# A change to a kernel

A Trainium2 kernel in raw Bass. Each change is traced through the code before it is run; then its result is given, and at the end why.

## The inputs

From the reference program:

~~~python
D_MODEL = 1024
BATCH = 1
SEQ = 512
DEPTH = 2
N_MIXERS = 2
EPS = 1e-6
NEG_INF = -1e30
HG_HEADS = 8
HG_DK = 128
HG_DV = D_MODEL // HG_HEADS
HG_CHUNK = 64
NSA_HEADS = 16
NSA_KV = 4
NSA_GROUP = NSA_HEADS // NSA_KV
NSA_HD = D_MODEL // NSA_HEADS
CMP_LEN = 32
CMP_STRIDE = 16
SEL_LEN = 64
SEL_TOPK = 16
WINDOW = 512
Q_BLOCK = 32
FORCED_SCORE = 1e4
D_FF = 2816
CONV_W = 3
DEPTH_2 = 1
D_MIX = D_MODEL
ATT_WIDTH = D_MIX // 2
POOL_WIDTH = D_MIX - ATT_WIDTH
HEAD_DIM = 64
N_HEADS = ATT_WIDTH // HEAD_DIM
IDX_HEADS = 4
IDX_DIM = 64
IDX_ROPE_DIM = 32
INDEX_TOPK = 256
POOL_WINDOWS = (2, 4, 8, 16)
N_POOL_GROUPS = len(POOL_WINDOWS)
POOL_CH = POOL_WIDTH // N_POOL_GROUPS
ROPE_THETA = 10000.0
NORM_EPS = 1e-6
Q_BLOCK_2 = 128
IN_SPLITS = (ATT_WIDTH, ATT_WIDTH, ATT_WIDTH, IDX_HEADS * IDX_DIM, IDX_DIM, IDX_HEADS, POOL_WIDTH)
IN_COLS = sum(IN_SPLITS)
_drawn_inputs = setup_inputs
def setup_inputs(seed=0):
    out = dict(first_inputs(seed))
    for name, value in second_inputs(seed + 1).items():
        if name != "x":
            out[name + "_2"] = value
    return out
def setup_inputs(seed=0):
    import zlib
    import numpy as np
    out = dict(_drawn_inputs(seed))
    spreads = {}
    factors = {'norm_mix': 4.153,
     'norm_ffn': 4.608,
     'hg_gnorm': 6.855,
     'nsa_cmp_pe': 4.018,
     'ffn_conv_b': 6.146,
     'ffn1_norm_2': 4.722,
     'mix_norm_2': 4.058,
     'q_norm_2': 8.0,
     'k_norm_2': 8.0,
     'ffn2_norm_2': 7.487,
     'pool_scale_2': 2.713}
    for name, (base, spread) in spreads.items():
        noise = np.random.default_rng([zlib.crc32(name.encode()), seed]).standard_normal(out[name].shape)
        drawn = base * np.exp(spread * noise) if base else spread * noise
        out[name] = __import__('jax').numpy.asarray(drawn.astype(out[name].dtype))
    for name, factor in factors.items():
        out[name] = (out[name] * factor).astype(out[name].dtype)
    return out
~~~

## The kernel

This version passes the check below. Parts that the changes do not touch are left out, as marked.

~~~python
import numpy as np
import concourse.bass as bass
import concourse.mybir as mybir
F32 = mybir.dt.float32
F32R = mybir.dt.float32r
I32 = mybir.dt.int32
ALU = mybir.AluOpType
ACT = mybir.ActivationFunctionType
AX = mybir.AxisListType
P = 128
S = 512
D = 1024
# ... lines 13 to 28 left out
    cols, at = [], {}
    def put(name, a):
        a = np.asarray(a, np.float32).reshape(P, -1)
        at[name] = (sum(c.shape[1] for c in cols), a.shape[1])
# ... lines 33 to 69 left out
    def at(self, key):
        if not self.table:
            return self.sem, 1
        return self.sem, self.table[self.name, key]
# ... lines 74 to 76 left out
    def wait_ge(self, sem, value):
        if self.passed.get(sem.name, 0) < value:
            self.e.wait_ge(sem, value)
            self.passed[sem.name] = value
# ... lines 81 to 88 left out
w_low mod_unit_added mod_ready small_vec vec_copied x_new scaled h_low dve_evac hg_placed hg_query hg_state head_scaled
# ... lines 90 to 101 left out
class Kernel:
# ... lines 103 to 131 left out
    def memory(self):
# ... lines 133 to 167 left out
        at = ar + 81920 + 5 * 512
# ... lines 169 to 185 left out
        at = [self.m_at]
# ... lines 187 to 230 left out
        place = {n: ar + 45056 + 8192 * j for j, n in enumerate(("t1", "t2", "t3", "t4"))}
        self.feat = {n: sb(f"feat_{n}", [P, 4, 2, 256], F32R, at=at) for n, at in place.items()}
        self.feat_raw = {n: sb(f"feat_raw_{n}", [P, 4, 2, 256], at=at) for n, at in place.items()}
        self.ring_hi = [sb(f"ring_hi{j}", [P, 2, S], F32R, at=place[n]) for j, n in enumerate(("t1", "t3"))]
        self.ring_lo = [sb(f"ring_lo{j}", [P, 2, S], F32R, at=place[n] + 4096) for j, n in enumerate(("t1", "t3"))]
# ... lines 236 to 265 left out
        io, at, used = self.io, {}, [0] * 4
# ... lines 267 to 283 left out
    def plan(self):
        io, self.unit = self.io, {}
        self.units, self.loads, self.load_at, self.slot, self.slot_before, self.raw_before = [], [], {}, [], [], []
        raw_held, split_held, turn = {}, {}, {"raw": 0, "split": 0}
        self.blocks = {}
        self.mod_b = self.v["ada_b"].rearrange("p (l a k) -> p l a k", l=2, a=6)
        def load(key, pieces, slot=None):
            if slot is None:
                slot, turn["raw"] = turn["raw"], (turn["raw"] + 1) % RAW
# ... lines 293 to 296 left out
        def unit(width, fast=None, slots=SPL):
# ... lines 298 to 318 left out
        def ffn(tag, gate_w, up_w, down_w):
            for g in range(PLAIN_GROUPS if tag in FAST else UP_GROUPS):
                pieces = both(gate_w, up_w, 2 * g)
                group((tag, g), lambda u, pieces=pieces: pieces(pairs_of(tag)[u]))
            if tag in FAST:
                for g in range(PLAIN_GROUPS, UP_GROUPS):
                    for name, w, k in (("a11", gate_w, 0), ("a12", gate_w, 1), ("a21", up_w, 0), ("a22", up_w, 1)):
                        self.blocks[tag, g, name] = w[512 * k:512 * k + 512, 256 * g:256 * g + 256].rearrange("(kk p) c -> p kk c", p=P)
                    for name in ("a11", "third", "a12", "a22", "chain"):
# ... lines 328 to 338 left out
        for kt in range(KD):
# ... lines 340 to 369 left out
            return self.loads[self.load_at[u]][1]
        return fast_slot(fast[1], WEIGHTS_IN.get(fast[2], PRODUCTS[fast[2]][0]))
    def raw(self, u):
        return self.w_raw[self.raw_slot(u)]
    def hi(self, u):
        return self.w_hi[self.slot[u]]
    def lo(self, u):
        return self.w_lo[self.slot[u]]
    def moving(self, feature, kt):
        if feature.startswith("t"):
            return self.feat[feature][:, kt, 0, :], self.feat[feature][:, kt, 1, :]
        kt, tok = kt + 4 * (feature[1] == "2"), slice(256 * (feature[2] == "2"), 256 * (feature[2] == "2") + 256)
        return self.h_hi[:, kt, tok], self.h_lo[:, kt, tok]
    def cb_of(self, tag, j):
        return self.gate_buf[:, j, :] if tag in FAST else self.cb[j][:, :]
    def half(self, t, width):
        if width > 512:
            return t[:, 0:width]
        return t[:, :].rearrange("p (a b) -> p a b", a=2)[:, :, 0:width]
MODS_HG, MODS_A = 40, 72
MODS_BESIDE_Q = 16
def mod_signal(m):
    return m % 4 if m < MODS_BESIDE_Q or MODS_HG <= m < MODS_A else m % 2
def mod_buffer(K, m):
    if m >= MODS_A:
        return K.m_acc[:, 2 + m % 2, :]
    if m < MODS_BESIDE_Q:
        return (K.m_raw[0][:, :], K.m_raw[1][:, :], K.m_acc[:, 2, :], K.m_acc[:, 3, :])[m % 4]
    return (K.m_raw[0][:, :], K.m_raw[1][:, :], K.m_acc[:, 4, :], K.w_raw[RAW][:, :])[mod_signal(m)]
def mods_beside(tag, n):
    if tag == "ffn_a":
        turn = n - 1 - (n > UP_GROUPS)
        return range(MODS_HG + 2 * turn, MODS_HG + 2 * turn + 2) if n != UP_GROUPS and 0 <= turn < (MODS_A - MODS_HG) // 2 else ()
    return range(MODS_A + n, MODS_A + n + 1) if tag == "ffn_b" and n < KD else ()
MOD_BESIDE = [(0, 2, 0), (0, 3, 1), (0, 4, 2), (0, 5, 3), (1, 0, 0), (1, 1, 0), (1, 2, 1), (1, 3, 2), (1, 4, 3), (1, 5, 4)]
POOL_SQUARES = ("hg", "ffn_a", "nsa")
HALVES = (1, 0)
PLAIN = {"ffn_b": "ffn_c", "ffn_c": "dsa_in", "dsa": "ffn_d"}
# ... lines 408 to 414 stand in the diff
            "p2": ("a12", "b21", "X"), "p4": ("a22", "t4", "Z"), "p3": ("s4", "b22", "Y")}
OPENING = ("p5", "p1", "p7", "p6")
WEIGHTS_IN = {"p5": "chain", "p6": "chain", "p3": "chain", "p7": "third"}
OPENS_WITH = {"chain": "a21", "third": "a11"}
LAST_READ = {"chain": "p3", "third": "p7", "a11": "p1", "a12": "p2", "a22": "p4"}
ADDED = {"p6": "a11", "p3": "a12"}
# ... lines 421 to 427 stand in the diff
    return up_banks(tag, g)["XYZW".index(role)]
def halves_of(tag):
    return (0, 1) if tag in ("ffn_c", "ffn_d") else HALVES
def pairs_of(h_tag):
    return (2, 3, 0, 1) if h_tag in ("ffn_c", "ffn_d") else (0, 1, 2, 3)
def up_banks(tag, g):
    first = 4 * ((g + (tag in ("ffn_c", "ffn_d"))) % 2)
    return range(first, first + 4)
OUT_PAIRS = {"hg": (0, 1, 2, 3), "nsa": (0, 1, 2, 3), "dsa": (2, 3, 0, 1)}
DSA_GROUPS = (("index", 1536, 324), ("k", 512, 512), ("q", 0, 512), ("u", 1860, 512), ("v", 1024, 512))
INDEX, KEYS, QUERIES, POOLED, VALUES = range(5)
DSA_LOW_BY_POOL = (7, 8, 9, 14, 18, 19)
TOP_K_ROUNDS = {5: 2, 6: 2, 7: 1, 8: 3, 9: 3, 10: 3, 11: 3, 12: 2, 13: 1, 14: 3, 15: 3, 16: 4, 17: 3}
def w_low(K, u):
    return K["w_low_pool" if u - K.unit["dsa", 0] in DSA_LOW_BY_POOL else "w_low"].at(u)
def norm_order(tag):
    return [4 * half + n for half in halves_of(tag) for n in range(4)]
def norm_bank(tag):
    return 4
def raw_free(K, e, key, before):
    if type(key) is tuple and key[1] == PLAIN_GROUPS:
        e.wait_ge(*K["unit_multiplied"].at(K.unit[key[0], 0] - 1))
    if type(before) is tuple:
        tag, g, name = before
        e.wait_ge(*K["w_low"].at(K.unit[tag, g, LAST_READ[name]]))
        for product, added in ADDED.items():
            if added == name:
                e.wait_ge(*K["pool_sum"].at((tag, g, PRODUCTS[product][0])))
    elif before is not None:
        e.wait_ge(*w_low(K, before))
def sync_program(K):
    nc, sp = K.nc, K.sp
    def weights(n):
        key, slot, pieces = K.loads[n]
        raw_free(K, sp, key, K.raw_before[n])
        for kk, cols, src in pieces:
            if kk is None:
                to = K.w_raw[slot][:, cols]
# ... lines 466 to 563 left out
    at = FIRST_SUMS_AT + KD * part + j
# ... lines 565 to 574 left out
def tensor_hgrn_first(K):
    pe, mm, u0 = K.pe, K.nc.tensor.matmul, K.unit["hg", "f"]
    for kt in range(KD):
# ... lines 578 to 581 left out
        if last:
            pe.wait_ge(*w_low(K, u))
# ... lines 584 to 590 left out
        else:
# ... lines 592 to 605 left out
            pe.wait_ge(*w_low(K, u))
# ... lines 607 to 613 left out
    for n in range(FIRST_TILES, KD):
        u = u0 + KD + n - FIRST_TILES
        hi, lo = K.hi(u), K.lo(u)
        pe.wait_ge(*w_low(K, u))
        for kt in range(KD):
# ... lines 619 to 650 left out
    for kt in norm_order(tag)[first:]:
# ... lines 652 to 662 left out
def tensor_unit_products(K, tag, u, items, done=None, midway=None):
    n = 0
    for at, (out, lhsT, rhs, start, stop) in enumerate(items):
# ... lines 666 to 678 left out
def feature_items(K, u, banks, moving=None, count=KD, by_bank=False, first=0):
# ... lines 680 to 684 left out
        kt, c, out = 2 * u[1] + kk, kk * 512 + n * P, K.ps[:, banks[n], :]
# ... lines 686 to 688 left out
def token_items(K, u, banks, width, by_bank=False, features=None, count=KD):
# ... lines 690 to 694 left out
        kt, w = 2 * u[1] + kk, slice(kk * 512, kk * 512 + width)
# ... lines 696 to 699 left out
def hid_items(K, u, n, banks, by_token, by_bank=False):
# ... lines 701 to 714 left out
def tensor_first_unit(K, h_tag, u0, banks, width=None):
    hi, lo = K.hi(u0), K.lo(u0)
    K.pe.wait_ge(*K["w_low"].at(u0))
    for kt in range(2):
# ... lines 719 to 734 left out
def tensor_group(K, h_tag, u0, banks, width=None, beside=None, tag=None, midway=None, first=False):
    pairs = pairs_of(h_tag)
    for u in range(4):
# ... lines 738 to 743 left out
        K.pe.wait_ge(*w_low(K, u0 + u))
        at = (u0 + u, pairs[u])
# ... lines 746 to 766 left out
def tensor_hgrn_beside(K, i):
    pe, (n, gi, u) = K.pe, beside_levels(i)
    at, banks, before = K.unit["hg", n, gi] + u, range(4, 8), beside_levels(i - 1) if i else ("q", 1, 3)
    pe.wait_ge(*K["w_low"].at(at))
    items = token_items(K, (at, u), banks, 512, by_bank=u == 3) if n == "v" else feature_items(K, (at, u), banks, by_bank=u == 3)
    for index, (out, lhsT, rhs, start, stop) in enumerate(items):
        if u == 0 and index < 12 and index % 3 == 0:
            evac_wait(K, pe, ("hg", before[0], 4 * before[1] + index // 3))
        ins = K.nc.tensor.matmul(out, lhsT, rhs, start=start, stop=stop)
        if u == 3 and index % 6 == 5 and index < 23:
            ins.then_inc(*K["feature_sum"].up((("hg_in", n, gi), index // 6)))
# ... lines 778 to 877 left out
        for after, fn in ((2, turn), (3, carry), (5, square_sum), (4, output)):
# ... lines 879 to 891 left out
    tile, at = K.decay_at[m] if m else (K.proj[:, 8:16, :].rearrange("p h t -> p (h t)"), 0)
# ... lines 893 to 906 left out
def tensor_out_unit(K, tag, i, u):
    gi, pair = HALVES[i], OUT_PAIRS[tag][u]
    at = K.unit[tag + "_out", gi] + u
    K.pe.wait_ge(*K["h_low"].at((tag + "_out", 2 * pair + 1)))
    K.pe.wait_ge(*w_low(K, at))
# ... lines 912 to 915 left out
def tensor_ffn(K, tag):
    pe = K.pe
    before = PLAIN_BEFORE.get(tag)
# ... lines 919 to 921 left out
    def emptied(g):
        if tag in FAST and g >= PLAIN_GROUPS:
# ... lines 924 to 930 left out
    for g in range(PLAIN_GROUPS if tag in FAST else UP_GROUPS):
# ... lines 932 to 935 left out
        tensor_group(K, tag, K.unit[tag, g], up_banks(tag, g), beside=beside if before and g == 0 else None,
                     first=g == 0 and not before)
    if tag in FAST:
        tensor_fast_up(K, tag, emptied)
    for h, half in enumerate(halves_of(tag)):
# ... lines 941 to 944 left out
        for pair in range(UP_GROUPS):
            u, final = K.unit[tag, "down"] + h * UP_GROUPS + pair, pair == UP_GROUPS - 1
            pe.wait_ge(*K["hid_low"].at((tag, h * UP_GROUPS + pair) if tag in FAST else (tag, pair, 1)))
            pe.wait_ge(*K["w_low"].at(u))
# ... lines 949 to 961 left out
                tensor_x_by_token(K, halves_of(tag)[1])
            if tag in MOD_AMID and h == 0 and pair == 8:
                part, slot = MOD_AMID[tag]
                emptied(UP_GROUPS - 1)
                pe.wait_ge(*K["mod_unit_added"].at((1, part, KD - 1)))
                tensor_mod_columns(K, (1, part), slot, 0)
            if tag == "ffn_a" and h and pair in MODS_IN_SECOND_HALF:
                part = MODS_IN_SECOND_HALF[pair]
                pe.wait_ge(*K["x_new"].at((tag, norm_order(tag)[3])))
                pe.wait_ge(*K["mod_unit_added"].at((1, part, KD - 1)))
                tensor_mod_columns(K, (1, part), part - 1, part + 3)
            if h and 1 <= pair < 5:
                if tag == "ffn_d":
                    tensor_store(K, pair - 1, halves_of(tag)[0])
def tensor_ffn_banks(K, tag, g):
    pe = K.pe
    if tag in PLAIN_BEFORE:
        before = PLAIN_BEFORE[tag]
        pe.wait_ge(*K["x_new"].at((before, norm_order(before)[4 * g + 3])))
        if g:
            pe.wait_ge(*K["rstd"].at((before, "ln")))
            if before == "ffn_b":
                pe.wait_ge(*K["final_step"].at("squares"))
        return
    before = {"ffn_a": "hg", "ffn_b": "nsa"}[tag]
    if g == 0:
        pe.wait_ge(*K["rstd"].at((before, "ln")))
    elif tag == "ffn_a":
        pe.wait_ge(*K["mod_ready"].at("mod10"))
    pe.wait_ge(*K["x_new"].at((before, 3)))
FREED_BY = {"X": "gate0", "Y": "gate1", "Z": "up0", "W": "u2"}
def fast_freed(K, tag, g, role):
    if role == "X" and tag not in PLAIN_BEFORE:
        return K["act_evac"].at((tag, "gate", g))
    return K["up_part"].at((tag, g, FREED_BY[role]))
def tensor_fast_up(K, tag, emptied):
    pe, ps = K.pe, K.ps
# ... lines 999 to 1005 stand in the diff
        if product == "p2":
            pe.wait_ge(*K["first_copied"].at((tag, g)))
        elif not opens:
            pe.wait_ge(*K["up_part"].at((tag, g, "up1" if product == "p3" else "u3")))
        if feature.startswith("t"):
            pe.wait_ge(*K["h_low"].at((tag, feature)))
        pe.wait_ge(*K["w_low"].at(u))
        hi, lo = K.hi(u), K.lo(u)
        for kt in range(4):
            m_hi, m_lo = K.moving(feature, kt)
            for f in range(2):
                out, w = ps[:, bank, f * 256:f * 256 + 256], slice(kt * 256 + f * P, kt * 256 + (f + 1) * P)
                K.nc.tensor.matmul(out, hi[:, w], m_hi, start=opens and kt == f == 0, stop=False, skip_group_check=True)
                K.nc.tensor.matmul(out, hi[:, w], m_lo, start=False, stop=False, skip_group_check=True)
                ins = K.nc.tensor.matmul(out, lo[:, w], m_hi, start=False, stop=kt == 3, skip_group_check=True)
        ins.then_inc(*K["unit_multiplied"].up(u))
def gate_items(K, u):
    items, hi, lo = [], K.hi(u[0]), K.lo(u[0])
    for kk in range(2):
        kt, c, out = 2 * u[1] + kk, slice(kk * 512, kk * 512 + 48), K.ps[0:48, 4, :]
        items += [(out, hi[:, c], K.h_hi[:, kt, :], kt == 0, False), (out, hi[:, c], K.h_lo[:, kt, :], False, False),
                  (out, lo[:, c], K.h_hi[:, kt, :], False, kt == KD - 1)]
    return items
def nsa_evac(K, e, gi):
    if gi == 4:
        e.wait_ge(*K["act_evac"].at(("nsa", gi, 2)))
    e.wait_ge(*K["dve_evac"].at(("nsa", gi, 3)))
def tensor_nsa_in(K):
    nc, pe = K.nc, K.pe
    def turn_pe(u):
        if u == 2:
            pe.wait_ge(*K.phase_landed.at("nsa"))
            pe.wait_ge(*K["dve_evac"].at(("nsa", 1, 0)))
            nc.tensor.transpose(K.ps[0:64, 4, 0:64], K.pe_rows[:, :], K.ident[0:64, 0:64]).then_inc(*K["pe_turned"].up(0))
    def hidden(u):
        if u == 0:
            nsa_evac(K, pe, 0)
# ... lines 1043 to 1065 left out
    for u in range(4):
        pe.wait_ge(*K["w_low"].at(u0 + u))
# ... lines 1068 to 1370 left out
def scalar_split(K, u):
# ... lines 1372 to 1375 left out
    if fast is not None and fast[2] in ADDED:
        act.wait_ge(*K["pool_sum"].at((*fast[:2], PRODUCTS[fast[2]][0])))
    elif fast is not None and fast[2] in WEIGHTS_IN:
# ... lines 1379 to 1383 left out
    K.nc.scalar.activation(K.half(K.hi(u), width), K.half(K.raw(u), width), ACT.Copy) \
# ... lines 1385 to 1433 left out
    for kt in range(KD):
# ... lines 1435 to 1446 left out
        kt = order[n]
# ... lines 1448 to 1459 left out
def scalar_norm_apply(K, tag, h_tag, bias, need=None):
# ... lines 1461 to 1463 left out
    for kt in range(KD):
        act.wait_ge(*K["scaled"].at((tag, kt)))
        hi, t = K.h_hi[:, kt, :], nt[kt % 4][:, :]
        K.nc.scalar.activation(hi, t, ACT.Identity, bias=bias(kt)).then_inc(*K["h_high"].up((h_tag, kt)))
# ... lines 1468 to 1471 left out
def scalar_norm(K, tag, h_tag, bias, need=None):
    scalar_rstd(K, tag)
    scalar_norm_apply(K, tag, h_tag, bias, need)
def plain_tile_free(K, e, tag, kt):
    if tag == "dsa":
        e.wait_ge(*K["unit_multiplied"].at(K.unit["dsa_out", HALVES[1]] + OUT_PAIRS["dsa"].index(kt // 2)))
def scalar_plain_high(K, tag, n):
    kt = norm_order(tag)[n]
# ... lines 1480 to 1484 left out
    kt = norm_order(tag)[n]
# ... lines 1486 to 1570 left out
        nc.scalar.activation(K.h_hi[:, h, :], hgrn_tiles(K, h)[0], ACT.Copy).then_inc(*K["h_high"].up(("hg_out", h)))
# ... lines 1572 to 1601 left out
        for after, fn in ((2, keep_turned), (5, rstd), (4, square), (6, high)):
# ... lines 1603 to 1607 left out
    for i, gi in enumerate(HALVES):
        u0 = K.unit[tag + "_out", gi]
        for u in range(4):
            if i and u < 2:
                scalar_squares(K, tag, 2 * u, 2 * u + 2)
            if 4 * i + u < 7:
                scalar_split(K, u0 + u + 2)
    scalar_squares(K, tag, 4, KD - 2)
    scalar_ln_exp(K)
    scalar_squares(K, tag, KD - 2, KD)
def scalar_dsa_out(K):
    for i, gi in enumerate(HALVES):
        u0 = K.unit["dsa_out", gi]
        for u in range(4):
            if i and u < 2:
                scalar_plain_square(K, "dsa", 2 * u)
                scalar_plain_square(K, "dsa", 2 * u + 1)
            elif i and u == 2:
                for n in range(4):
                    scalar_plain_high(K, "dsa", n)
            if 4 * i + u < 7:
                scalar_split(K, u0 + u + 2)
    for n in range(4, KD):
        if n == 6:
            scalar_split(K, u0 + 5)
        scalar_plain_high(K, "dsa", n)
    for n in range(4, KD):
        scalar_plain_square(K, "dsa", n)
def scalar_ln_exp(K):
    K.nc.scalar.add_instruction(mybir.InstLoadActFuncSet(name=K.nc.get_next_instruction_name(), act_func_set_id=LN_EXP, ins=[], outs=[]))
def scalar_mod_rows(K, layer, bank):
    K.act.wait_ge(*K["mod_rows"].at(layer))
    K.nc.scalar.activation(K.mod_rows[:, :], K.ps[:, bank:bank + 2, :].rearrange("p b c -> p (b c)"), ACT.Copy) \
        .then_inc(*K["mod_rows_kept"].up(layer))
def scalar_features(K, tag, u):
    before = PLAIN_BEFORE.get(tag)
    if before and 2 <= u < 4:
        for kt in range(4 * (u - 2), 4 * (u - 2) + 4):
# ... lines 1646 to 1653 stand in the diff
    nc, act, order, first = K.nc, K.act, fast_order(), K.unit[tag, PLAIN_GROUPS, "p5"]
    early = slice(0, 256)
    def first_sum(g):
        return K.ps[:, fast_bank(tag, g, "X"), :].rearrange("p (f t) -> p f t", f=2)
    def gate(g):
        act.wait_ge(*(K["up_part"].at((tag, g, "gate2")) if conv is None else K["hid_conv"].at((tag, g, 1, 2))))
        nc.scalar.activation(K.gate_buf[:, :, :], K.gate_buf[:, :, :], ACT.Silu).then_inc(*K["silu"].up((tag, g)))
    def begin_conv(g):
        wt, bias = K.v[f"conv_w{conv}"].rearrange("p (w k) -> p w k", w=3), K.v[f"conv_b{conv}"]
        act.wait_ge(*K["act_evac"].at((tag, "gate", g)))
        act.wait_ge(*K["up_part"].at((tag, g, "gate1")))
        act.wait_ge(*K["hid_gated"].at((tag, g - 1) if g > PLAIN_GROUPS else (tag, g - 1, 1)))
        for j in range(2):
            f = 2 * g + j
            nc.scalar.activation(K.gate_buf[:, j, :], K.gate_raw[:, j, :], ACT.Identity, bias=bias[:, f:f + 1], scale=wt[:, 2, f:f + 1]) \
            .then_inc(*K["act_evac"].up((tag, "conv", g, j)))
# ... lines 1670 to 1675 stand in the diff
                act.wait_ge(*K["up_part"].at((tag, g - 1, "gate1")))
            nc.scalar.activation(K.u2[:, :, :], first_sum(g), ACT.Copy).then_inc(*K["first_copied"].up((tag, g)))
            if conv is not None and g > PLAIN_GROUPS:
                gate(g - 1)
        elif product == "p2" and conv is not None:
            act.wait_ge(*K["unit_multiplied"].at(first + n))
            if g > PLAIN_GROUPS:
                act.wait_ge(*K["hid_conv"].at((tag, g - 1, 1, 2)))
            nc.scalar.activation(K.gate_raw[:, :, early], first_sum(g), ACT.Copy).then_inc(*K["act_evac"].up((tag, "gate", g)))
        elif product == "p3":
            if conv is None:
                gate(g)
            else:
                begin_conv(g)
        if g == UP_GROUPS - 1 and product in ("p7", "p6"):
            scalar_hid_high(K, tag, int(product == "p6"))
    if conv is not None:
        gate(UP_GROUPS - 1)
def scalar_hid_high(K, tag, n):
    pair, act = n % UP_GROUPS, K.act
    if n < 2:
        act.wait_ge(*K["unit_multiplied"].at(K.unit[tag, UP_GROUPS - 1, ("p5", "p7")[n]]))
    else:
        act.wait_ge(*K["unit_multiplied"].at(K.unit[tag, "down"] + n - 2))
    act.wait_ge(*K["hid_gated"].at((tag, pair, 1) if pair < PLAIN_GROUPS else (tag, pair)))
    K.nc.scalar.activation(K.ring_hi[n % 2][:, :, :], K.hid[:, 2 * pair:2 * pair + 2, :], ACT.Copy).then_inc(*K["hid_high"].up((tag, n)))
def scalar_ffn(K, tag, conv=False):
    nc, act = K.nc, K.act
    for g in range(PLAIN_GROUPS if tag in FAST else UP_GROUPS):
        u0 = K.unit[tag, g]
        for u in range(4):
            scalar_split(K, u0 + u + 2)
            if tag in FAST and (g, u) == (PLAIN_GROUPS - 1, 3):
                scalar_split(K, u0 + 6)
            if g == 0 and u == 2 and tag in PLAIN_BEFORE:
                scalar_plain_rstd(K, PLAIN_BEFORE[tag])
            if tag in FAST:
                scalar_features(K, tag, 4 * g + u)
        act.wait_ge(*K["unit_multiplied"].at(u0 + 3))
        if tag in FAST and g == PLAIN_GROUPS - 1:
            scalar_split(K, u0 + 7)
        for j in range(2):
            act.wait_ge(*(K["hid_conv"].at((tag, g, j, 2)) if conv else K["hid_scaled"].at((tag, g, j))))
            nc.scalar.activation(K.cb_of(tag, j), K.cb_of(tag, j), ACT.Silu).then_inc(*K["silu"].up((tag, g, j)))
        for j in range(0 if tag in FAST else 2):
# ... lines 1721 to 1726 stand in the diff
        scalar_split(K, down + n + 2)
        if tag in FAST and n + 2 < KF:
            scalar_hid_high(K, tag, n + 2)
        if tag == "ffn_d" and 5 <= n < 9:
            scalar_x_by_token(K, n - 5, halves_of(tag)[1])
        if tag != "ffn_d" and 0 <= n - UP_GROUPS < 4:
            if tag in PLAIN:
                scalar_plain_high(K, tag, n - UP_GROUPS)
                scalar_plain_square(K, tag, n - UP_GROUPS)
            else:
                scalar_squares(K, tag, n - UP_GROUPS, n - UP_GROUPS + 1)
    if tag in PLAIN:
        for n in range(4, KD):
            if n == 7:
                scalar_split(K, down + KF + 1)
            scalar_plain_high(K, tag, n)
        for n in range(4, KD):
            scalar_plain_square(K, tag, n)
    elif tag != "ffn_d":
        scalar_squares(K, tag, 4, KD - 2)
        scalar_ln_exp(K)
        scalar_squares(K, tag, KD - 2, KD)
def scalar_x_by_token(K, t, half):
    if t == 0:
        K.act.wait_ge(*K["unit_multiplied"].at(K.unit["ffn_d", "down"] - 1))
    K.act.wait_ge(*K["x_by_token"].at(t))
    K.nc.scalar.activation(K.out_tok[:, t, half * 512:(half + 1) * 512], K.ps[:, 4 + t, :], ACT.Copy).then_inc(*K["x_by_token_kept"].up(t))
def scalar_nsa_in(K):
    nc, act = K.nc, K.act
    def evac(gi, n):
        b = 4 * (gi % 2) + n
        act.wait_ge(*K["unit_multiplied"].at(K.unit["nsa", gi] + 3))
        if gi == 0:
            for half in range(2):
                ins = nc.scalar.activation(K.nc_kv[0:64, n // 2, n % 2 * 2 + half, :], K.ps[64 * half:64 * half + 64, b, :], ACT.Copy)
            ins.then_inc(*K["act_evac"].up(("nsa", gi, n)))
        elif gi < 3:
            for half in range(2):
# ... lines 1765 to 1788 left out
        at, w = ROW_AT[t], (t + 1) * P
# ... lines 1790 to 1794 left out
        at, w = {4: (0, 512), 6: (1024, 256)}[bank]
# ... lines 1796 to 1923 left out
        at, w = ROW_AT[t], (t + 1) * P
# ... lines 1925 to 1929 left out
        at, w = {4: (0, 512), 6: (1024, 256)}[bank]
# ... lines 1931 to 1985 left out
def vector_split(K, u):
# ... lines 1987 to 1992 left out
    K.nc.vector.tensor_tensor(K.half(K.lo(u), width), K.half(K.raw(u), width), hi, ALU.subtract) \
        .then_inc(*K["w_low"].up(u))
def vector_mod_unit(K, m):
    dve, (layer, part, slot), kt = K.dve, MOD_BESIDE[m // KD], m % KD
    raw, acc, c = mod_buffer(K, m), K.m_acc[:, slot, :], K.cvec[:, kt:kt + 1]
    dve.wait_ge(*K.mod_landed[mod_signal(m)].at(m))
    if kt == 0:
        ins = K.nc.vector.tensor_scalar(acc, raw, c, None, ALU.mult)
    else:
        dve.wait_ge(*K["mod_unit_added"].at((layer, part, kt - 1)))
        ins = K.nc.vector.scalar_tensor_tensor(acc, raw, c, acc, ALU.mult, ALU.add)
# ... lines 2004 to 2019 left out
def vector_start(K):
# ... lines 2021 to 2056 left out
    def low(kt):
        dve.wait_ge(*K["h_high"].at(("whole", kt)))
        nc.vector.tensor_tensor(K.h_lo[:, kt, :], K.h_whole[kt % 2][:, :], K.h_hi[:, kt, :].bitcast(F32), ALU.subtract) \
            .then_inc(*K["h_low"].up(("hg_in", kt)))
# ... lines 2061 to 2085 left out
    low(0)
# ... lines 2087 to 2089 left out
    for kt in range(KD):
# ... lines 2091 to 2100 left out
        if kt + 1 < KD:
            low(kt + 1)
# ... lines 2103 to 2116 left out
def vector_norm_apply(K, tag, h_tag, scale, bias, need=None):
# ... lines 2118 to 2122 left out
    def low(kt):
        t, hi, lo = nt[kt % 4][:, :], K.h_hi[:, kt, :].bitcast(F32), K.h_lo[:, kt, :]
        dve.wait_ge(*K["h_high"].at((h_tag, kt)))
        nc.vector.scalar_tensor_tensor(lo, t, bias(kt), hi, ALU.add, ALU.subtract).then_inc(*K["h_low"].up((h_tag, kt)))
    for kt in range(KD):
        nc.vector.scalar_tensor_tensor(nt[kt % 4][:, :], K.xT[:, kt, :], scale(kt), rstd[:, :], ALU.mult, ALU.mult) \
            .then_inc(*K["scaled"].up((tag, kt)))
        if kt:
            low(kt - 1)
        if kt == 2:
            vector_split(K, first_unit(K, h_tag) + 1)
    low(KD - 1)
def vector_plain_low(K, tag, n):
    kt = norm_order(tag)[n]
# ... lines 2137 to 2214 left out
def vector_hgrn_mix(K):
# ... lines 2216 to 2292 left out
    def low(h):
        dve.wait_ge(*K["h_high"].at(("hg_out", h)))
        dve.wait_ge(*K["hg_out"].at(h))
        nc.vector.tensor_tensor(K.h_lo[:, h, :], hgrn_tiles(K, h)[0], K.h_hi[:, h, :].bitcast(F32), ALU.subtract) \
            .then_inc(*K["h_low"].up(("hg_out", h)))
# ... lines 2298 to 2326 left out
    for i in range(KD + 6):
# ... lines 2328 to 2333 left out
        for after, fn in ((3, states), (5, normed), (6, low)):
            if 0 <= i - after < KD:
                fn(i - after)
def vector_add_to_x(K, tag, kt, gain):
    x = K.xT[:, kt, :]
    if tag.startswith("ffn"):
        last = K.unit[tag, "down"] + (halves_of(tag).index(kt // 4) + 1) * UP_GROUPS - 1
# ... lines 2341 to 2349 left out
def vector_norm_tail(K, tag, gain):
    order = norm_order(tag)
    vector_add_to_x(K, tag, order[4], gain)
    vector_add_to_x(K, tag, order[5], gain)
    vector_square_sum(K, tag, 4)
    vector_add_to_x(K, tag, order[6], gain)
    vector_square_sum(K, tag, 5)
    vector_add_to_x(K, tag, order[7], gain)
def vector_out_proj(K, tag, gain, beside=None):
    K.dve.wait_ge(*K["mod_ready"].at("ms04" if tag == "hg" else "ms14"))
    if tag == "hg":
        K.dve.wait_ge(*K.x_landed.at("back"))
    for i, gi in enumerate(HALVES):
        u0 = K.unit[tag + "_out", gi]
        for u in range(4):
            if 4 * i + u < 7:
                vector_split(K, u0 + u + 2)
            if beside and 4 * i + u < 7:
                vector_mod_unit(K, 8 * beside + 4 * i + u)
        for n in range(4 if i == 0 else 0):
            vector_add_to_x(K, tag, 4 * gi + n, gain)
    vector_norm_tail(K, tag, gain)
    if beside:
        vector_mod_unit(K, 8 * beside + 7)
def vector_dsa_out(K):
    for i, gi in enumerate(HALVES):
        u0 = K.unit["dsa_out", gi]
        for u in range(4 if i == 0 else 3):
            if i and u == 2:
                for n in range(4):
                    vector_plain_low(K, "dsa", n)
            vector_split(K, u0 + u + 2)
        if i == 0:
            for n in range(4):
                vector_add_to_x(K, "dsa", 4 * gi + n, lambda kt: 1.0)
    vector_plain_tail(K, "dsa", lambda kt: 1.0, u0 + 5)
def feature_raw(K, tag, kt):
    return K["h_high"].at((tag, "raw", kt)) if tag in PLAIN_BEFORE else K["pool_sum"].at((tag, "raw", kt // 2))
# ... lines 2388 to 2413 stand in the diff
        .then_inc(*K["h_low"].up((tag, name)))
def vector_fast_up(K, tag, conv):
    nc, dve, first, before = K.nc, K.dve, K.unit[tag, PLAIN_GROUPS, "p5"], PLAIN_BEFORE.get(tag)
    gate_buf, gate_raw, u2 = K.gate_buf, K.gate_raw, K.u2[:, :, :]
    early, late = slice(0, 256), slice(256, 512)
    part = lambda g, name: K["up_part"].at((tag, g, name))
    made = lambda g, name: K["up_part"].up((tag, g, name))
    two = lambda g: K.hid[:, 2 * g:2 * g + 2, :]
    over = lambda tokens, n: K.rstd_of[before][:, tokens].unsqueeze(1).broadcast_to([P, 2, n])
    def bank(g, role):
        return K.ps[:, fast_bank(tag, g, role), :].rearrange("p (f t) -> p f t", f=2)
    def end_conv(g):
        wt = K.v[f"conv_w{conv}"].rearrange("p (w k) -> p w k", w=3)
        for sh in (1, 2):
            for j in range(2):
                f = 2 * g + j
                dve.wait_ge(*(K["act_evac"].at((tag, "conv", g, j)) if sh == 1 else K["hid_conv"].at((tag, g, j, 1))))
                nc.vector.scalar_tensor_tensor(gate_buf[:, j, sh:S], gate_raw[:, j, 0:S - sh], wt[:, 2 - sh, f:f + 1], gate_buf[:, j, sh:S],
                                               ALU.mult, ALU.add).then_inc(*K["hid_conv"].up((tag, g, j, sh)))
    def gated(g):
        dve.wait_ge(*K["silu"].at((tag, g)))
        dve.wait_ge(*(part(g, "up0") if before is None else part(g, "scaled")))
        nc.vector.tensor_tensor(two(g), two(g), gate_buf[:, :, :], ALU.mult).then_inc(*K["hid_gated"].up((tag, g)))
    order = fast_order()
    for n, (g, product) in enumerate(order):
        if g > PLAIN_GROUPS and product == "p5":
            if conv is None:
                gated(g - 1)
            else:
                end_conv(g - 1)
        elif product == "p7":
            if conv is not None and g > PLAIN_GROUPS:
                gated(g - 1)
            if before == "ffn_b" and g - PLAIN_GROUPS < KD:
                vector_final_x(K, g - PLAIN_GROUPS)
        dve.wait_ge(*K["unit_multiplied"].at(first + n))
        if product == "p6":
            dve.wait_ge(*K["first_copied"].at((tag, g)))
            nc.vector.tensor_tensor(u2, bank(g, "W"), u2, ALU.subtract).then_inc(*made(g, "u2"))
            dve.wait_ge(*part(g, "u2"))
            nc.vector.tensor_tensor(two(g)[:, :, late], u2, bank(g, "Z"), ALU.add).then_inc(*made(g, "u3"))
            dve.wait_ge(*part(g, "u3"))
            nc.vector.tensor_tensor(two(g)[:, :, late], two(g)[:, :, late], bank(g, "Y"), ALU.subtract).then_inc(*made(g, "up1"))
        elif product == "p2" and conv is None:
            dve.wait_ge(*K["hid_gated"].at((tag, g - 1) if g > PLAIN_GROUPS else (tag, g - 1, 1)))
            nc.vector.tensor_tensor(gate_buf[:, :, early], bank(g, "X"), over(early, 256), ALU.mult).then_inc(*made(g, "gate0"))
        elif product == "p4":
            nc.vector.tensor_tensor(two(g)[:, :, early], u2, bank(g, "Z"), ALU.add).then_inc(*made(g, "up0"))
        elif product == "p3":
            late_gate = gate_buf if conv is None else gate_raw
            nc.vector.tensor_tensor(late_gate[:, :, late], bank(g, "Y"), u2, ALU.subtract).then_inc(*made(g, "gate1"))
            if conv is None:
                dve.wait_ge(*part(g, "gate1"))
                nc.vector.tensor_tensor(gate_buf[:, :, late], gate_buf[:, :, late], over(late, 256), ALU.mult).then_inc(*made(g, "gate2"))
                nc.vector.tensor_tensor(two(g), two(g), over(slice(0, S), S), ALU.mult).then_inc(*made(g, "scaled"))
# ... lines 2469 to 2474 stand in the diff
    if conv is not None:
        end_conv(UP_GROUPS - 1)
    gated(UP_GROUPS - 1)
def vector_hid_low(K, tag, n):
    pair, ring = n % UP_GROUPS, n % 2
    K.dve.wait_ge(*K["hid_high"].at((tag, n)))
    K.nc.vector.tensor_tensor(K.ring_lo[ring][:, :, :], K.hid[:, 2 * pair:2 * pair + 2, :], K.ring_hi[ring][:, :, :].bitcast(F32), ALU.subtract) \
        .then_inc(*K["hid_low"].up((tag, n)))
def vector_ffn(K, tag, gain, conv=None):
    nc, dve, cb = K.nc, K.dve, [K.cb_of(tag, j) for j in range(2)]
    before = PLAIN_BEFORE.get(tag)
    if conv is not None:
        wt, bias = K.v[f"conv_w{conv}"].rearrange("p (w k) -> p w k", w=3), K.v[f"conv_b{conv}"]
    for g in range(PLAIN_GROUPS if tag in FAST else UP_GROUPS):
        u0, banks = K.unit[tag, g], up_banks(tag, g)
        for u in range(4):
            vector_split(K, u0 + u + 2)
            if g == 0 and u == 2 and before == "ffn_b":
                vector_final_rstd(K)
            if tag in FAST:
                if (g, u) == (PLAIN_GROUPS - 1, 3):
                    vector_split(K, u0 + 6)
                vector_features(K, tag, 4 * g + u)
            elif g == 1 and before == "ffn_b":
                vector_final_x(K, 2 * u)
                vector_final_x(K, 2 * u + 1)
        dve.wait_ge(*K["unit_multiplied"].at(u0 + 3))
        gates, ups = [K.ps[:, banks[j], :] for j in range(2)], [K.ps[:, banks[2 + j], :] for j in range(2)]
        if conv is not None:
            for j in range(2):
                f = 2 * g + j
                if g and tag not in FAST:
                    dve.wait_ge(*K["hid_high"].at((tag, g - 1, j)))
                nc.vector.tensor_scalar(cb[j], gates[j], wt[:, 2, f:f + 1], bias[:, f:f + 1], ALU.mult, ALU.add) \
                    .then_inc(*K["hid_conv"].up((tag, g, j, 0)))
            for sh in (1, 2):
                for j in range(2):
                    f = 2 * g + j
                    dve.wait_ge(*K["hid_conv"].at((tag, g, j, sh - 1)))
                    nc.vector.scalar_tensor_tensor(cb[j][:, sh:S], gates[j][:, 0:S - sh], wt[:, 2 - sh, f:f + 1], cb[j][:, sh:S],
                                                   ALU.mult, ALU.add).then_inc(*K["hid_conv"].up((tag, g, j, sh)))
        else:
            factors = K.rstd_of[before][:, :]
            if g == 0:
                dve.wait_ge(*(K["final_step"].at("product") if before == "ffn_b" else K["rstd"].at(before)))
            for j in range(2):
                if g and tag not in FAST:
                    dve.wait_ge(*K["hid_high"].at((tag, g - 1, j)))
                nc.vector.tensor_tensor(cb[j], gates[j], factors, ALU.mult).then_inc(*K["hid_scaled"].up((tag, g, j)))
            ups = [K.up_scaled[j][:, :] for j in range(2)]
            for j in range(2):
# ... lines 2526 to 2531 stand in the diff
                dve.wait_ge(*K["hid_scaled"].at((tag, g, 2 + j)))
            nc.vector.tensor_tensor(K.hid[:, 2 * g + j, :] if tag in FAST else cb[j], cb[j], ups[j], ALU.mult).then_inc(*K["hid_gated"].up((tag, g, j)))
        for j in range(0 if tag in FAST else 2):
            hi = K.hid_hi[:, 2 * g + j, :]
            dve.wait_ge(*K["hid_high"].at((tag, g, j)))
            nc.vector.tensor_tensor(K.hid_lo[:, 2 * g + j, :], cb[j], hi.bitcast(F32), ALU.subtract) \
                .then_inc(*K["hid_low"].up((tag, g, j)))
    if tag in FAST:
        vector_fast_up(K, tag, conv)
    down, order = K.unit[tag, "down"], norm_order(tag)
    if tag == "ffn_c":
        dve.wait_ge(*K["x_new"].at(("final", KD - 1)))
    for n in range(KF - 1):
        vector_split(K, down + n + 2)
        if tag in FAST and n + 2 < KF:
            vector_hid_low(K, tag, n + 2)
        for m in mods_beside(tag, n):
            vector_mod_unit(K, m)
        if tag in MOD_AMID and n == 9:
            vector_mod_add(K, 1, MOD_AMID[tag][0], 0)
            if tag == "ffn_a":
                vector_scales(K, 1, 1, "norm_mix")
        if tag == "ffn_a" and n - UP_GROUPS - 2 in MODS_IN_SECOND_HALF:
            vector_mod_add(K, 1, MODS_IN_SECOND_HALF[n - UP_GROUPS - 2], MODS_IN_SECOND_HALF[n - UP_GROUPS - 2] + 3)
        if n == UP_GROUPS:
            for kt in order[:4]:
                vector_add_to_x(K, tag, kt, gain)
        if tag in PLAIN and 0 <= n - UP_GROUPS < 4:
            vector_plain_low(K, tag, n - UP_GROUPS)
        if tag == "ffn_d" and 2 <= n - UP_GROUPS < 6:
            vector_store(K, n - UP_GROUPS - 2, order[0] // 4)
    if tag in PLAIN:
        vector_plain_tail(K, tag, gain, down + KF + 1)
    elif tag == "ffn_d":
        for t in range(TT):
            vector_add_by_token(K, t, halves_of(tag)[1], gain(0))
    else:
        vector_norm_tail(K, tag, gain)
# ... lines 2570 to 2626 left out
def vector_nsa_mix(K):
# ... lines 2628 to 2630 left out
        at, w, head = ROW_AT[t], (t + 1) * P, unit_of(u)[1]
# ... lines 2632 to 2645 left out
    def low(p):
        dve.wait_ge(*K["h_high"].at(("nsa_out", p)))
        nc.vector.tensor_tensor(K.h_lo[:, p, :], K.ps[:, OUT_BANK, :], K.h_hi[:, p, :].bitcast(F32), ALU.subtract) \
            .then_inc(*K["h_low"].up(("nsa_out", p)))
# ... lines 2650 to 2676 left out
    for n in range(UNITS + 4):
        if n >= 7 and n % 4 == 3:
            low((n - 7) // 4)
# ... lines 2680 to 2789 left out
    at, w = ROW_AT[t], (t + 1) * P
# ... lines 2791 to 2798 left out
def vector_dsa_mix(K):
# ... lines 2800 to 2804 left out
        at, w = {5: (512, 512), 6: (1024, 256)}[bank]
# ... lines 2806 to 2809 left out
    def low(v):
        dve.wait_ge(*K["h_high"].at(("dsa_out", v)))
        nc.vector.tensor_tensor(K.h_lo[:, v, :], K.ps[:, OUT_BANK, :], K.h_hi[:, v, :].bitcast(F32), ALU.subtract) \
            .then_inc(*K["h_low"].up(("dsa_out", v)))
# ... lines 2814 to 2817 left out
    for n in range(HEADS + 4):
# ... lines 2819 to 2834 left out
        if n >= 5 and n % 2:
            low((n - 5) // 2)
# ... lines 2837 to 2849 left out
    for m in range(5):
        o, w = K.const_at[f"level{m}"]
        K.nc.gpsimd.dma_start(K.c2[f"level{m}"], K.io["const2"][:, o:o + w]).then_inc(*K.levels_landed.more("hg"))
    for m in range(18 + STEP_BEHIND):
        gpsimd_mod_load(K, m)
        if 7 <= m < 14:
            gpsimd_decay(K, m - 6)
    gpsimd_hgrn_mix(K)
    for m in range(34, 39):
        gpsimd_mod_load(K, m)
    gpsimd_squares(K, "hg")
    gpsimd_mod_load(K, 39)
    gpsimd_features_raw(K, "ffn_a")
    gpsimd_sums(K, "ffn_a")
    for m in range(MODS_HG, MODS_HG + 24):
        gpsimd_mod_load(K, m)
    for n in range(1, 4):
        gpsimd_square(K, "ffn_a", n)
        for m in range(MODS_HG + 22 + 2 * n, MODS_HG + 24 + 2 * n):
            gpsimd_mod_load(K, m)
    for m in range(MODS_HG + 30, MODS_A):
        gpsimd_mod_load(K, m)
    gpsimd_phase(K, "nsa", "ffn_a")
    gpsimd_nsa(K)
    gpsimd_squares(K, "nsa")
    gpsimd_features_raw(K, "ffn_b")
    gpsimd_sums(K, "ffn_b")
    for m in range(MODS_A, 80):
        gpsimd_mod_load(K, m)
    gpsimd_plain_squares(K, "ffn_b")
    if "ffn_c" in FAST:
        gpsimd_sums(K, "ffn_c")
    gpsimd_plain_squares(K, "ffn_c")
    gpsimd_phase(K, "dsa", "ffn_c")
    gpsimd_dsa(K)
    gpsimd_plain_squares(K, "dsa")
    gpsimd_sums(K, "ffn_d")
def gpsimd_features_raw(K, tag):
# ... lines 2888 to 2894 stand in the diff
    def add(g, name, block, after, value):
        slot = fast_slot(g, after)
        K.pool.wait_ge(*value)
        out = K.w_raw[slot][:, :].rearrange("p (kk c) -> p kk c", kk=4)
        K.nc.gpsimd.dma_start(out, K.blocks[tag, g, block], accum_op=ALU.add).then_inc(*K.sum_landed[sum_signal(g, after)].up((tag, g, name), 16))
    def landed(g, name):
        return K.raw_landed[fast_slot(g, name)].at((tag, g, name))
    def first(g):
        add(g, "s1", "a22", "chain", landed(g, "chain"))
    def third(g):
        add(g, "s3", "a21", "third", landed(g, "third"))
    def summed(g, product, after):
        chain, block = K.w_raw[fast_slot(g, "chain")][:, :], ADDED[product]
        K.pool.wait_ge(*K.raw_landed[fast_slot(g, block)].at((tag, g, block)))
        K.pool.wait_ge(*K["w_low"].at(K.unit[tag, g, after]))
        K.nc.gpsimd.tensor_tensor(chain, chain, K.w_raw[fast_slot(g, block)][:, :], ALU.add).then_inc(*K["pool_sum"].up((tag, g, PRODUCTS[product][0])))
    first(PLAIN_GROUPS)
    third(PLAIN_GROUPS)
    for g in range(PLAIN_GROUPS, UP_GROUPS):
        summed(g, "p6", "p5")
        if g + 1 < UP_GROUPS:
            first(g + 1)
        summed(g, "p3", "p6")
        if g + 1 < UP_GROUPS:
            third(g + 1)
def gpsimd_square(K, tag, n):
    sq, acc, order = K.scratch[tag][0], K.sq_sum[tag], norm_order(tag)
    K.pool.wait_ge(*K["squared"].at((tag, order[n])))
    if n > 1:
        K.pool.wait_ge(*K["squares_added"].at((tag, n - 1)))
    K.nc.gpsimd.tensor_tensor(acc[:, :], sq[0][:, :] if n == 1 else acc[:, :], sq[n % 2][:, :], ALU.add) \
        .then_inc(*K["squares_added"].up((tag, n)))
def gpsimd_squares(K, tag):
    for n in range(1, 4):
        gpsimd_square(K, tag, n)
def gpsimd_plain_squares(K, tag):
    for n in range(1, 4):
        for s in PLAIN_SUMS[tag]:
# ... lines 2933 to 2940 left out
    kt = m % KD
    started, ahead = (0, 4 if m < MODS_BESIDE_Q else 2) if m < MODS_HG else (MODS_HG, 4) if m < MODS_A else (MODS_A, 2)
    if m - ahead >= started:
        before = MOD_BESIDE[(m - ahead) // KD]
# ... lines 2945 to 3053 left out
def gpsimd_dsa(K):
    nc, pool = K.nc, K.pool
    def low(u):
        pool.wait_ge(*K["w_high"].at(u))
        hi = K.hi(u)[:, :].bitcast(F32)
        nc.gpsimd.tensor_tensor(K.lo(u)[:, :], K.raw(u)[:, :], hi, ALU.subtract).then_inc(*K["w_low_pool"].up(u))
# ... lines 3060 to 3084 left out
    for u in DSA_LOW_BY_POOL[:3]:
        low(K.unit["dsa", 0] + u)
    rotate("k", K.tk, 1)
    low(K.unit["dsa", 0] + DSA_LOW_BY_POOL[3])
    rotate("q", K.tq, 0)
    for u in DSA_LOW_BY_POOL[4:]:
        low(K.unit["dsa", 0] + u)
# ... lines 3092 to 3116 left out
    K = Kernel(nc, io, const_at, table)
# ... lines 3118 to 3142 left out
~~~

## The check

Each version is built for the chip and then run in the instruction-level simulator with its race detector on. The run must end, and the outputs must be finite and agree with the reference within bounds. A version can fail by a data race, a semaphore race, a deadlock, NaN or inf, wrong values, a read of memory that it has not written, or a refusal by the build. The simulator fills memory that was never written with NaN and refuses most reads of bytes that still belong to an earlier tile.

## Change 1, to the kernel above

~~~diff
--- before.py
+++ after.py
@@ -408,7 +408,7 @@
 PLAIN_BEFORE = {h_tag: tag for tag, h_tag in PLAIN.items()}
 PLAIN_SUMS = {"ffn_b": ("ffn_b", "final"), "ffn_c": ("ffn_c",), "dsa": ("dsa",)}
 FAST = ("ffn_a", "ffn_b", "ffn_c", "ffn_d")
-PLAIN_GROUPS = 2
+PLAIN_GROUPS = 1
 MORE_RAW = 6
 FAST_SPL = 3
 PRODUCTS = {"p5": ("s1", "t1", "Y"), "p1": ("a11", "b11", "X"), "p7": ("s3", "t3", "Z"), "p6": ("s2", "t2", "W"),
@@ -421,7 +421,7 @@
 def fast_order():
     return [(g, p) for g in range(PLAIN_GROUPS, UP_GROUPS) for p in PRODUCTS]
 def fast_slot(g, name):
-    return ("chain", "third", "a11", "a12", "a22").index(name) + (0 if g % 2 else 5)
+    return ("chain", "third", "a11", "a12", "a22").index(name) + (5 if (g - PLAIN_GROUPS) % 2 == 0 else 0)
 def sum_signal(g, name):
     return 2 * (g % 2) + (name == "third")
 def fast_bank(tag, g, role):
@@ -999,7 +999,9 @@
     for g, product in fast_order():
         u, (_, feature, role) = K.unit[tag, g, product], PRODUCTS[product]
         bank, opens = fast_bank(tag, g, role), product in OPENING
-        if g < PLAIN_GROUPS + 2:
+        if g < 2:
+            tensor_ffn_banks(K, tag, g)
+        elif g < PLAIN_GROUPS + 2:
             emptied(g - 2)
         elif opens:
             pe.wait_ge(*fast_freed(K, tag, g - 2, role))
@@ -1646,8 +1648,8 @@
             K.act.wait_ge(*K["x_new"].at((before, kt)))
             K.nc.scalar.activation(K.features_raw[:, kt, :], K.xT[:, kt, :], ACT.Copy, scale=K.plain_gain[before][:, kt:kt + 1]) \
                 .then_inc(*K["h_high"].up((tag, "raw", kt)))
-    if u >= 4:
-        name = ("t1", "t3", "t2", "t4")[u - 4]
+    if 2 <= u:
+        name = ("t1", "t3", "t2", "t4")[u - 2]
         K.act.wait_ge(*K["feature_made"].at((tag, name)))
         K.nc.scalar.activation(K.feat[name][:, :, 0, :], K.feat_raw[name][:, :, 1, :], ACT.Copy).then_inc(*K["h_high"].up((tag, name)))
 def scalar_fast_up(K, tag, conv):
@@ -1670,6 +1672,8 @@
     for n, (g, product) in enumerate(order):
         if 0 < n < len(order) + SPL - 3:
             scalar_split(K, first + n + 3)
+        if n == 1:
+            scalar_features(K, tag, 5)
         if product == "p1":
             act.wait_ge(*K["unit_multiplied"].at(first + n))
             if g > PLAIN_GROUPS:
@@ -1721,6 +1725,7 @@
             act.wait_ge(*K["hid_gated"].at((tag, g, j)))
             nc.scalar.activation(K.hid_hi[:, 2 * g + j, :], K.cb[j][:, :], ACT.Copy).then_inc(*K["hid_high"].up((tag, g, j)))
     if tag in FAST:
+        scalar_features(K, tag, 4)
         scalar_fast_up(K, tag, {"ffn_a": 0, "ffn_b": 1}.get(tag))
     down = K.unit[tag, "down"]
     for n in range(KF - 1):
@@ -2388,26 +2393,26 @@
 def vector_features(K, tag, u):
     nc, dve, raw = K.nc, K.dve, K.features_raw
     early, late = slice(0, 256), slice(256, 512)
-    if u in (3, 4):
-        for kt in range(4 * u - 12, 4 * u - 8):
+    if u in (2, 3):
+        for kt in range(4 * u - 8, 4 * u - 4):
             dve.wait_ge(*feature_raw(K, tag, kt))
     def made(name, a, b):
         nc.vector.tensor_tensor(K.feat_raw[name][:, :, 1, :], a, b, ALU.subtract).then_inc(*K["feature_made"].up((tag, name)))
     def low(name):
         vector_feature_low(K, tag, name)
-    if u == 3:
+    if u == 2:
         made("t1", raw[:, 0:4, early], raw[:, 0:4, late])
+    elif u == 3:
+        low("t1")
+        made("t3", raw[:, 0:4, late], raw[:, 4:8, late])
     elif u == 4:
-        made("t3", raw[:, 0:4, late], raw[:, 4:8, late])
-        low("t1")
-    elif u == 5:
+        low("t3")
         dve.wait_ge(*K["feature_made"].at((tag, "t3")))
         made("t2", raw[:, 0:4, early], K.feat_raw["t3"][:, :, 1, :])
-        low("t3")
-    elif u == 6:
+    elif u == 5:
+        low("t2")
         dve.wait_ge(*K["feature_made"].at((tag, "t2")))
         made("t4", raw[:, 4:8, early], K.feat_raw["t2"][:, :, 1, :])
-        low("t2")
 def vector_feature_low(K, tag, name):
     K.dve.wait_ge(*K["h_high"].at((tag, name)))
     K.nc.vector.tensor_tensor(K.feat[name][:, :, 1, :], K.feat_raw[name][:, :, 1, :], K.feat[name][:, :, 0, :].bitcast(F32), ALU.subtract) \
@@ -2469,6 +2474,8 @@
         if 0 < n < len(order) + SPL - 3:
             vector_split(K, first + n + 3)
         if n == 1:
+            vector_features(K, tag, 5)
+        if n == 2:
             vector_feature_low(K, tag, "t4")
         if g == UP_GROUPS - 1 and product in ("p6", "p2"):
             vector_hid_low(K, tag, int(product == "p2"))
@@ -2526,6 +2533,7 @@
                 nc.vector.tensor_tensor(ups[j], K.ps[:, banks[2 + j], :], factors, ALU.mult).then_inc(*K["hid_scaled"].up((tag, g, 2 + j)))
         if tag in FAST and g == PLAIN_GROUPS - 1:
             vector_split(K, u0 + 7)
+            vector_features(K, tag, 4)
         for j in range(2):
             dve.wait_ge(*K["silu"].at((tag, g, j)))
             if conv is None:
@@ -2888,7 +2896,7 @@
     K.pool.wait_ge(*K["h_low"].at((tag, KD - 1)))
     for j in range(4):
         two = slice(2 * j, 2 * j + 2)
-        K.pool.wait_ge(*K["w_low"].at(K.unit[tag, 0] + min(j + 3, 5)))
+        K.pool.wait_ge(*K["w_low"].at(K.unit[tag, 0] + min(j + 1, 3)))
         K.nc.gpsimd.tensor_tensor(K.features_raw[:, two, :], K.h_hi[:, two, :].bitcast(F32), K.h_lo[:, two, :].bitcast(F32), ALU.add) \
             .then_inc(*K["pool_sum"].up((tag, "raw", j)))
 def gpsimd_sums(K, tag):
~~~

### Trace

1. The hunks, in order.
- `PLAIN_GROUPS` goes from 2 to 1: only g = 0 is plain, and `fast_order()` starts at g = 1.
- `fast_slot`: the `w_raw` offset now follows the parity of `g - PLAIN_GROUPS`.
- `tensor_fast_up`: g = 1 calls `tensor_ffn_banks`; g = 2 calls `emptied(0)`; PSUM banks from `fast_bank`.
- `scalar_features`: the high copy of `feat[name]` starts at u = 2 (t1, t3, t2, t4 for u = 2..5); semaphores `feature_made`, `h_high`.
- `scalar_fast_up`: `scalar_features(K, tag, 5)` at n = 1.
- `scalar_ffn`: `scalar_features(K, tag, 4)` before the fast part.
- `vector_features`: every step moves one u earlier, and `low` comes before `made`; `features_raw`, `feat_raw`, `h_low`.
- `vector_fast_up`: `vector_features(5)` at n = 1, low of t4 at n = 2.
- `vector_ffn`: `vector_features(4)` after `vector_split(u0 + 7)`.
- `gpsimd_features_raw`: waits on `w_low` of unit `u0 + min(j + 1, 3)`.

2. Slots. Old: g = 2 gave offset 5, g = 3 gave 0. New: g = 1 gives (1 - 1) % 2 == 0, offset 5; g = 2 gives 0; g = 3 gives 5. The first fast group keeps slots 5 to 9. `sum_signal` still uses `g % 2`, so neighbours g = 1, 2 use signals {2, 3} and {0, 1}; they stay distinct.

3. ffn_a and ffn_b (`before` is None), g = 0. The vector stream: split(u0+2); split(u0+3); split(u0+4), features(2); split(u0+5), split(u0+6), features(3).
- features(2): `range(4*2 - 8, 4*2 - 4)` = kt 0..3, so `pool_sum` raw 0 and 1. GpSimd writes these after `w_low` of u0+1 and u0+2. u0+2 is split at u = 0; the split of u0+1 is earlier (`vector_split(K, first_unit(K, h_tag) + 1)` in `vector_norm_apply`). No cycle.
- features(3): kt 4..7, raw 2 and 3, both behind `w_low(u0+3)`, made at u = 1.
- `low("t1")` waits `h_high(t1)`. ScalarE copies t1 at u = 2 after `feature_made(t1)`, then at u = 3 issues split(u0+5), split(u0+6) and waits for `feature_made(t3)`. VectorE's splits of u0+5 and u0+6 come before its features(3), the same order as on ScalarE, so both advance.

4. Later feature steps, all tags. `vector_features(4)`: `low("t3")` needs ScalarE's u = 3 copy, already issued; `made("t2")` follows the `feature_made(t3)` wait. One hazard: `low` writes `feat[t3][:, :, 1, :]`, which sits at the same address as `feat_raw["t3"][:, :, 1, :]` (both `at=place[n]`, same shape). `low("t3")` computes raw minus hi in place. The old order was `made("t2")` reading `feat_raw["t3"]`, then `low("t3")`. The new order is `low("t3")`, then `made("t2", raw[:, 0:4, early], K.feat_raw["t3"][:, :, 1, :])`. So t2 now reads bytes that `low("t3")` writes. The only wait between them is `feature_made(t3)`, which marks the earlier `made`, not the `low`; `low` increments `h_low`, and nothing waits on it before `made("t2")`. The Trainium skill, "VectorE: DVE Perf Modes", states that a read after a write on VectorE without a semaphore is not safe. This is an unordered read after write, and the value read is the remainder, not t3. The same holds at u = 5: `low("t2")` then `made("t4")` reading `feat_raw["t2"]`.

5. When is that reached in ffn_a? VectorE needs `unit_multiplied(u0+3)`, the conv steps, split(u0+7), then features(4). The PE finishes group 0 with `w_low` of u0..u0+3, all made earlier. ScalarE after u = 3: wait `unit_multiplied(u0+3)`, `scalar_split(u0+7)`. What the split waits for is in left-out lines (slot freed, load landed). Unit u0+7 is the fourth fast unit, p6 of g = 1: `pool_sum(s2)` from `summed(g, "p6", "p5")`, which waits `w_low` of p5 = u0+4, made at u = 2. With `FAST_SPL = 3` its slot probably needs p5 multiplied; the PE's p5 needs `tensor_ffn_banks(ffn_a, 1)`: `mod_ready("mod10")` and `x_new(hg, 3)`, plus `h_low(t1)`, made at u = 3. Where mod10 is raised is left out; the old plain g = 1 took the same wait at the same place in the PE stream, right after group 0, with VectorE no further than here. No printed line blocks the path, so features(4) of ffn_a is reached.

6. Raw loads for g = 1. `raw_free`: `key[1] == PLAIN_GROUPS` waits `unit_multiplied(K.unit[tag, 0] - 1)`, the end of the previous phase. The chain load feeds `first(1)` on GpSimd, issued after `gpsimd_features_raw`, which ends behind `w_low(u0+3)`. VectorE's split(u0+4) at u = 2 needs that sum; `w_low(u0+3)` was made at u = 1, so the sum can land. This is why the cap of 3 matters, and it holds.

7. ffn_c and ffn_d (`before` set). ScalarE at u = 2 writes `features_raw` kt 0..3, then waits `feature_made(t1)`; VectorE features(2) waits `h_high` raw 0..3. At u = 3 ScalarE writes kt 4..7, then waits t3; VectorE waits raw 4..7, then makes t3. No cycle. For ffn_c, `vector_final_x` now runs at p7 for `g - 1 < KD`. `tensor_ffn_banks(ffn_c, 1)` waits `final_step("squares")`, raised in left-out lines. These come after ffn_a in any case.

8. n = 1 in the fast loops. VectorE at n = 1 (p1): wait `unit_multiplied(first+1)`, split(first+4), features(5): `low("t2")` needs ScalarE's `scalar_features(4)`, issued before `scalar_fast_up` and behind `feature_made(t2)`. ScalarE at n = 1: split(first+4), then the t4 copy behind `feature_made(t4)`, then `first_copied`. The PE's p6 (n = 3) needs `h_low(t2)`, made at VectorE n = 1, which depends only on p1. Low of t4 at n = 2 needs p7 multiplied, which needs `h_low(t3)`. All can be met.

9. `emptied(0)` at g = 2 and `fast_freed(g - 2)` from g = 3 refer to groups 0 and 1, whose keys exist: `act_evac(tag, "gate", 1)` and `up_part(tag, 1, ...)` are raised in the fast loops. `hid_gated` for `g == PLAIN_GROUPS` uses `(tag, 0, 1)`, raised by plain group 0. `scalar_features` is called with u at most 5, so `[u - 2]` stays in range.

10. Weighing. No deadlock shows in the printed lines for ffn_a. The first fault, on every schedule, is in `vector_features(K, "ffn_a", 4)`: `low("t3")` overwrites the shared bytes of `feat`/`feat_raw` t3, and `made("t2")` reads them next on the same engine with no wait on `h_low(t3)`. The race detector should flag this at that read. Should it let same-engine order pass, a stale-tile refusal on the aliased name comes at that read; as the result it is less likely, since it ranks after the missing order. The forecast is a data race.

Verdict before the run: it fails with a data race (chance of passing: 3 in 100).

### Result

The version failed with a data race.

~~~text
RaceCondition: Single-core race (core 0)
READ(feat_raw_t3_169) without proper synchronization with prior op WRITE(feat_t3_165) which is DVE instruction #382, but this READ is only synchronized with DVE instructions through #378.
Prior Instruction I-20173 : DVE TensorTensor wait:S[h_high]>=34 out=[dt.float32r@feat_t3_165_set+256:[[2048, 128], [512, 4], [1, 256]]] in=[dt.float32@feat_raw_t3_169_set+256:[[2048, 128], [512, 4], [1, 256]], dt.float32@feat_t3_165_set:[[2048, 128], [512, 4], [1, 256]]] op=AluOpType.subtract  update:S[h_low]++1
Current Instruction I-20175 : DVE TensorTensor wait:S[feature_made]>=2 out=[dt.float32@feat_raw_t2_168_set+256:[[2048, 128], [512, 4], [1, 256]]] in=[dt.float32@features_raw_162_set:[[4096, 128], [512, 4], [1, 256]], dt.float32@feat_raw_t3_169_set+256:[[2048, 128], [512, 4], [1, 256]]] op=AluOpType.subtract  update:S[feature_made]++1
~~~

## Trying a fix

Step 4 found it: I-20173 is `low("t3")`, DVE instruction #382, writing `feat_t3`; I-20175 is `made("t2", ...)`, reading the same bytes as `feat_raw_t3`, ordered only through #378, and its own wait, `feature_made` >= 2, does not cover #382. A wait alone would deliver the remainder, so `made` must come first, at u = 5 too.

~~~diff
--- before.py
+++ after.py
@@ -2407,11 +2407,11 @@
         made("t3", raw[:, 0:4, late], raw[:, 4:8, late])
     elif u == 4:
-        low("t3")
         dve.wait_ge(*K["feature_made"].at((tag, "t3")))
         made("t2", raw[:, 0:4, early], K.feat_raw["t3"][:, :, 1, :])
+        low("t3")
     elif u == 5:
-        low("t2")
         dve.wait_ge(*K["feature_made"].at((tag, "t2")))
         made("t4", raw[:, 4:8, early], K.feat_raw["t2"][:, :, 1, :])
+        low("t2")
 def vector_feature_low(K, tag, name):
     K.dve.wait_ge(*K["h_high"].at((tag, name)))
~~~

Each difference is now read whole before its remainder replaces it, as in the passing kernel, and each `made` needs only an earlier `feature_made`, so no wait cycle appears. The risk is a hidden fault: the last fast group, g = 10, now holds slots 0 to 4, and a mod load into `K.w_raw[RAW]` likely depends on which group used that slot last. Left-out lines decide that, so a pass is likely but not sure. Chance of passing: 62 in 100.

The patched version passed the check.

The pass confirms the new order at both `u == 4` and `u == 5`; neither swap was tested alone, and nothing ran on a chip. The patch cures the fault and gives up only the change's order of `low` before `made` there. "each `made` needs only an earlier `feature_made`" is too wide: `made("t1", ...)` and `made("t3", ...)` rest on `feature_raw` waits. The forecast's mod-load risk guessed at left-out lines.

## Why change 1 failed

The deciding rule comes from the message and from the Trainium skill, "VectorE: DVE Perf Modes": a VectorE read after a VectorE write of the same bytes needs a wait or an explicit drain; queue order is not enough. Before the change, `made` read the difference first and `low` replaced it afterwards, so the wait on the difference's own writer was enough for `made`'s read.

The results on a chip would be wrong too: by the code, t2 and t4 would be formed wholly or partly from remainders.

The trace in hindsight. Step 4 decided it, by the real cause.

Steps 5 and 7 rested on left-out lines (`scalar_split`'s waits, `mod10`, `final_step("squares")`), and step 5 guessed at the slot of unit u0+7. The message shows that the run reached `vector_features` at `u == 4`; the patched version differs only in the reorder, and its pass settles those deadlock doubts in the simulator. The message also settles step 10's doubt: same-engine order was not accepted. The second place, `low("t2")` before `made("t4")`, was not reached in the failing run; the patched version does not have it.

To carry over. When a change reorders steps on one engine, check whether differently named tensors share an address, and whether an in-place step now runs before a reader of the old value. A wait on the first writer's semaphore does not cover a later overwrite.
